# A change to a kernel

A Trainium2 kernel in raw Bass. Each change is traced through the code before it is run; then its result is given, and at the end why.

## The inputs

From the reference program:

~~~python
D_MODEL = 1024
BATCH = 1
SEQ = 512
DEPTH = 1
GRID_W = 64
CTX_LEN = 256
RET_HEADS = 4
RET_DK = 128
RET_DV = 128
RET_CHUNK = 128
GLA_HEADS = 4
GLA_DK = 64
GLA_DV = 128
GLA_RANK = 16
GLA_TAU = 16.0
GLA_CHUNK = 64
RET_WIDTH = RET_HEADS * RET_DV
GLA_WIDTH = GLA_HEADS * GLA_DV
D_MIX = RET_WIDTH + GLA_WIDTH
D_FF = 2816
N_MOD = 9
ROPE_BASE = 10000.0
EPS = 1e-6
IN_WIDTHS = (RET_HEADS * RET_DK, RET_HEADS * RET_DK, RET_WIDTH, RET_WIDTH,
             GLA_HEADS * GLA_DK, GLA_HEADS * GLA_DK, GLA_WIDTH, GLA_WIDTH, GLA_RANK, GLA_RANK)
IN_COLS = sum(IN_WIDTHS)
IN_SPLITS = tuple(int(v) for v in np.cumsum(IN_WIDTHS)[:-1])
N_ATTN_HEADS = 8
HEAD_DIM = 64
ATTN_WIDTH = N_ATTN_HEADS * HEAD_DIM
N_RG_BLOCKS = 8
RG_WIDTH = 512
RG_BLOCK = RG_WIDTH // N_RG_BLOCKS
MIX_WIDTH = ATTN_WIDTH + RG_WIDTH
IN_COLS_2 = 3 * ATTN_WIDTH + 2 * RG_WIDTH
DILATED_PATTERNS = ((128, 1), (512, 4), (2048, 16))
BAND_BLOCK = 64
ROPE_THETA = 10000.0
CONV_WIDTH = 4
RG_C = 8.0
def setup_inputs(seed=0):
    out = dict(first_inputs(seed))
    for name, value in second_inputs(seed + 1).items():
        if name != "x":
            out[name + "_2"] = value
    return out
def setup_inputs(seed=0):
    import zlib
    import numpy as np
    out = dict(_drawn_inputs(seed))
    spreads = {}
    factors = {'norm1_w': 5.843,
     'ret_norm_w': 6.61,
     'gla_norm_w': 6.976,
     'norm3_w': 6.271,
     'rg_a_b_2': 8.0,
     'rg_x_b_2': 8.0,
     'norm_cross_g_2': 8.0,
     'norm_mem_g_2': 6.988,
     'norm_mlp_g_2': 5.491}
    for name, (base, spread) in spreads.items():
        noise = np.random.default_rng([zlib.crc32(name.encode()), seed]).standard_normal(out[name].shape)
        drawn = base * np.exp(spread * noise) if base else spread * noise
        out[name] = jnp.asarray(drawn.astype(out[name].dtype))
    for name, factor in factors.items():
        out[name] = (out[name] * factor).astype(out[name].dtype)
    return out
~~~

## The kernel

This version passes the check below. Parts that the changes do not touch are left out, as marked.

~~~python
import math
from contextlib import ExitStack
import numpy as np
import concourse.bass as bass
from concourse import mybir
P = 128
D = 1024
KC = D // P
LAT, CTX = 512, 256
TOK = LAT + CTX
HALF = TOK // 2
DFF = 2816
# ... lines 13 to 16 left out
NMOD = 9
EPS = 1e-6
RING = 4
PANEL = KC * P
# ... lines 21 to 50 left out
P_CO = P_CQ + 4
P_MLP = P_CO + 4
N_PANELS = P_MLP + 2 * DFF2 // P
# ... lines 54 to 65 stand in the diff
WIN_ALONE = 18
WIN_CONTEXT = 16
FILL = (18, 19, 20, 21)
# ... lines 69 to 74 left out
DH = 64
# ... lines 76 to 82 left out
TILES = TOK // P
LT = LAT // P
HEADS = 4
LR_COLS = 48
LR_ROWS = 112
UW = 896
LEVELS = (1, 2, 4, 8, 16, 32, 64)
MASKED = len(LEVELS)
TOP = MASKED + 2
# ... lines 92 to 99 stand in the diff
    with ExitStack() as stack:
        KB = 1024
        origin = -(-nc.sbuf_base // 64) * 64
        def at(name, cols, offset, dt=f32, rows=P):
            return nc.alloc_sbuf_tensor_at(name, [rows, cols], dt, offset=origin + offset)
        R_RAW, R_HI, R_LO, R_XL, R_XC, R_H, R_G = 0, 16 * KB, 32 * KB, 48 * KB, 64 * KB, 72 * KB, 120 * KB
        R_TMP, R_ADA, R_VEC = 168 * KB, 180 * KB, 202 * KB
# ... lines 107 to 124 left out
        up_b = at("up_b", TOK, R_TMP)
        p7s = at("p7s", HALF, R_TMP + 6 * KB)
        s3 = at("s3", 512, R_TMP + 3 * KB)
        act_a = at("act_a", 2 * TOK, R_TMP)
        prod = at("prod", 2 * TOK, R_TMP + 6 * KB)
        ada_at = (R_MORE, R_H + 6 * KB, R_H + 30 * KB, R_G + 33 * KB, R_H + 15 * KB, R_H + 39 * KB, R_G, R_G + 8 * KB)
        ada_f = [at(f"ada_f{k}", KC * ADA_COLS, ada_at[k]) for k in range(KC)]
# ... lines 132 to 142 stand in the diff
        eps_t, zero_t, row_sel = eps_zero[:, 0:1], eps_zero[:, 1:2], eps_zero[:, 2:4]
        head_rms = at("head_rms", 2 * LT, R_VEC + 2336)
        rms = at("rms", LT + TILES, R_VEC + 5952)
        v_sum = at("v_sum", TILES * HEADS, R_VEC + 4992)
# ... lines 147 to 153 stand in the diff
        gg = at("gg", HEADS * LAT, R_G + 28 * KB)
        gf = at("gf", 2 * TOK, R_G + 36 * KB)
        gb = at("gb", 2 * TOK, R_G + 42 * KB)
        rv = at("rv", LT * 512, R_ADA)
        gv = at("gv", LT * 512, R_ADA + 8 * KB)
        gq = at("gq", 2 * LAT, R_ADA + 16 * KB)
# ... lines 160 to 186 left out
        s_gla = at("s_gla", 2 * TILES * LAT, R_G)
        ctx_k = [at(f"ctx_k{hp}", 2 * CTX, R_G + (12 + 12 * hp) * KB) for hp in range(2)]
        q_lv = at("q_lv", 2 * LAT, R_ADA)
        k_lv = at("k_lv", 2 * LAT, R_ADA + 4 * KB)
        d_lv = at("d_lv", 4 * LAT, R_H + 32 * KB)
        cum = at("cum", 4 * LAT, R_H + 40 * KB)
# ... lines 193 to 202 stand in the diff
        ru = at("ru", 4 * LAT, R_G + 24 * KB)
        ry = at("ry", 4 * LAT, R_G + 32 * KB)
        ck = at("ck", HEADS * CTX, R_G + 40 * KB)
        cv = at("cv", 2 * 512, R_G + 44 * KB)
        cs_in = at("cs_in", 2 * LAT, R_ADA)
        pos_i = at("pos_i", LAT, R_ADA + 4 * KB, i32)
        angle = at("angle", LAT, R_ADA + 6 * KB)
        turns = at("turns", LAT, R_ADA + 8 * KB)
        cs2 = at("cs2", 2 * LAT, R_TMP + 8 * KB)
        mem_sq = at("mem_sq", KC * CTX, R_ADA + 10 * KB)
        mem_sum = at("mem_sum", CTX, R_ADA + 18 * KB)
# ... lines 214 to 220 stand in the diff
        prob_b = at("prob_b", P_BUFS // 2 * LAT, R_XC)
        stat = at("stat", 3 * P_BUFS, R_ADA + 16 * KB)
        inv_diag = at("inv_diag", P_BUFS * P, R_ADA + 17 * KB)
        prob_t = [[at("prob_t00", LT * LAT, R_H + 32 * KB), at("prob_t01", LT * LAT, R_ADA)],
                  [at("prob_t10", LT * LAT, R_G + 24 * KB), at("prob_t11", LT * LAT, R_G + 32 * KB)]]
        uc = at("uc", 4 * LAT, R_ADA)
        rg_sb = at("rg_sb", 16 * P, R_ADA + 8 * KB)
# ... lines 228 to 232 left out
        ps = stack.enter_context(nc.psum_tensor("ps", [P, 8 * 512], f32))
        def bank(b, n=512, c0=0):
            return ps[:, b * 512 + c0:b * 512 + c0 + n]
        sems = {}
        def sem(name):
            sems[name] = stack.enter_context(nc.semaphore(name))
            return sems[name]
        raw_ready = [sem(f"raw_ready{s}") for s in range(RING)]
        hi_done, lo_done, panel_done = sem("hi_done"), sem("lo_done"), sem("panel_done")
        ada_ready = [sem(f"ada_ready{s}") for s in range(ADA_RING)]
# ... lines 243 to 249 stand in the diff
        condt_loaded, condt_ready, ada_mods = sem("condt_loaded"), sem("condt_ready"), sem("ada_mods")
        act_chain, dve_chain = sem("act_chain"), sem("dve_chain")
        mods_ready = sem("mods_ready")
        silu_done, up_evac, ghi_done, g_ready, down_evac = (sem(n) for n in ("silu_done", "up_evac", "ghi_done", "g_ready", "down_evac"))
        sq_ready, sum_done, stats_ready, root_ready, diag_ready, rstd_ready, xn_ready, hhi_done, h_ready = (
            sem(n) for n in ("sq_ready", "sum_done", "stats_ready", "root_ready", "diag_ready", "rstd_ready", "xn_ready", "hhi_done",
                             "h_ready"))
        out_done = sem("out_done")
        small_loaded = sem("small_loaded")
        mem_loaded, pos_loaded, win2_evac, cs_arg, cs_ready, rope2_done, bias_loaded, rg_loaded, cq_evac = (
            sem(n) for n in ("mem_loaded", "pos_loaded", "win2_evac", "cs_arg", "cs_ready", "rope2_done", "bias_loaded", "rg_loaded", "cq_evac"))
        a_scores, a_max, a_exp, a_prob, a_trans, a_copied, a_values = (
            sem(n) for n in ("a_scores", "a_max", "a_exp", "a_prob", "a_trans", "a_copied", "a_values"))
        rg_conv, rg_gates, rg_sig, rg_la, rg_exp, rg_v, rg_root, rg_hid = (
            sem(n) for n in ("rg_conv", "rg_gates", "rg_sig", "rg_la", "rg_exp", "rg_v", "rg_root", "rg_hid"))
        ls_exp, lsig_ready = sem("ls_exp"), sem("lsig_ready")
        lr_lo_done = sem("lr_lo_done")
        lr_split, lr_pe, lr_act, gate_act, gate_dve = (sem(n) for n in ("lr_split", "lr_pe", "lr_act", "gate_act", "gate_dve"))
        win_evac, rope_loaded, rope_done, u_loaded, masks_loaded = (
            sem(n) for n in ("win_evac", "rope_loaded", "rope_done", "u_loaded", "masks_loaded"))
        decay_made, exp_ready, s_ready, s_evac, pv_done = (sem(n) for n in ("decay_made", "exp_ready", "s_ready", "s_evac", "pv_done"))
        o_ready, o_copied, osq_ready, var_ready, oroot_ready, o_scaled, ohi_done, mix_ready = (
            sem(n) for n in ("o_ready", "o_copied", "osq_ready", "var_ready", "oroot_ready",
                             "o_scaled", "ohi_done", "mix_ready"))
        means_ready, rows_ready = sem("means_ready"), sem("rows_ready")
        mem_squared, mem_summed, mem_stats, mem_root, mem_inverse, mem_hi, mem_ready = (
            sem(n) for n in ("mem_squared", "mem_summed", "mem_stats", "mem_root", "mem_inverse", "mem_hi", "mem_ready"))
        lat_rows, gelu_done = sem("lat_rows"), sem("gelu_done")
        cum_ready, hdiag_ready, spread_ready = sem("cum_ready"), sem("hdiag_ready"), sem("spread_ready")
        rv_copied = sem("rv_copied")
        pair_rows = sem("pair_rows")
        last_ready = sem("last_ready")
        keys_ready = sem("keys_ready")
        h32_done, t_sums, t_rounded, t_ready, t4_rounded, t4_ready = (
            sem(n) for n in ("h32_done", "t_sums", "t_rounded", "t_ready", "t4_rounded", "t4_ready"))
        s_made, s_hi, s_lo, prod_done, seeded, x_silu, b_made, p1_made, g1_rounded, out_half = (
            sem(n) for n in ("s_made", "s_hi", "s_lo", "prod_done", "seeded", "x_silu", "b_made", "p1_made", "g1_rounded", "out_half"))
        qk_copied, v_centred = sem("qk_copied"), sem("v_centred")
        d_ready, x_ready, qk_ready, unit_ready, unit_dve, unit_act, ctx_arg, ctx_exp = (
            sem(n) for n in ("d_ready", "x_ready", "qk_ready", "unit_ready", "unit_dve", "unit_act", "ctx_arg", "ctx_exp"))
# ... lines 290 to 300 left out
        def apart_means():
            return ps[:, :].rearrange("p (t n) -> p t n", n=2 * 512)[:, :, 512:513].rearrange("p t o -> p (t o)")
# ... lines 303 to 312 left out
        def vcol(name, j=0, n=1):
            return vec[:, VEC_AT[name] + j:VEC_AT[name] + j + n]
# ... lines 315 to 334 left out
        norms = [Norm(0, TOK, (sc(0), sc(1)), (md(0, 0), md(1, 0))),
                 Norm(1, TOK, (sc(2), sc(3)), (md(0, 3), md(1, 3))),
                 Norm(2, LAT, (sc(4),), (md(0, 6),)),
                 Norm(3, LAT, (vc("final_norm_w"),), None, True),
                 Norm(4, LAT, (sc(0),), None),
                 Norm(5, LAT, (vc("norm_cross_g_2"),), None),
# ... lines 341 to 343 left out
        def hidden_groups():
            f, rows = 0, []
            f = FF
            for layer, (p0, T, sizes, gated) in ((1, (P_FFN2, LAT, FF_GROUPS, True)), (2, (P_MLP, LAT, (8,) * 4, False))):
                p, o = p0, L1_OUTS + (KC, 6 * KC)[layer - 1]
                for n, g in enumerate(sizes):
                    n_up = (2 if gated else 1) * g
                    rows.append(dict(layer=layer, n=n, T=T, g=g, gated=gated, p_up=p, p_down=p + n_up, f0=f, o0=o, last=n == len(sizes) - 1))
                    p += n_up + KC
                    f += g
                    o += KC
# ... lines 355 to 360 stand in the diff
            return L1_OUTS + {1: 0, 2: 1, 3: 4, 4: 4, 5: 5, 6: 6, 7: 10}[n] * KC
        def pair_group(m):
# ... lines 363 to 395 left out
        SELF = attention_items(8, aq, ak, av, DH, LAT, 0, 0, 12)
# ... lines 397 to 423 left out
            return 4 * ((u + 1) % 2) + 2 * a
        def scores_of(a):
# ... lines 426 to 431 stand in the diff
                h = slice(e * KC // 2 * CTX, (e + 1) * KC // 2 * CTX)
# ... lines 433 to 448 stand in the diff
                    sp.wait_ge(ada_used, ada_rows(k - ADA_RING + 1))
                sp.dma_start(ada_w[:, j * D:(j + 1) * D], ada_t[k]).then_inc(ada_ready[j], 16)
            def first_panel(p):
                s = p % RING
                if p >= RING:
                    sp.wait_ge(lo_done, p - RING + 1)
                    sp.dma_start(raw[:, s * PANEL:(s + 1) * PANEL], panels[p]).then_inc(raw_ready[s], 16)
# ... lines 456 to 459 left out
            first_panel(L1_DOWN[0])
            first_panel(L1_DOWN[0] + 1)
# ... lines 462 to 467 stand in the diff
                p0 = L1_DOWN[n] if kind == "d" else pair_panel(n)
                for p in range(p0, p0 + (4 if kind == "d" else 2)):
# ... lines 470 to 476 left out
            with sp.Fori(P_WIN // RING, N_PANELS // RING) as i:
                for s in range(RING):
                    sp.wait_ge(lo_done, (i - 1) * RING + s + 1)
                    sp.dma_start(raw[:, s * PANEL:(s + 1) * PANEL],
                                 panels[ds(i * RING + s, 1)].rearrange("a p n -> (a p) n")).then_inc(raw_ready[s], 16)
            for kc in range(KC):
                sp.wait_ge(xn_ready, norms[7].xn0 + kc + 1)
                sp.dma_start(out[0, :, kc * LAT:(kc + 1) * LAT], x_lat[:, kc * LAT:(kc + 1) * LAT]).then_inc(out_done, 16)
            sp.wait_ge(out_done, 16 * KC)
        @block.gpsimd
        def _(pool):
# ... lines 488 to 505 left out
            pool.memset(ones_k[:, :], 1.0 / D).then_inc(consts, 1)
            pool.memset(eps_t, EPS).then_inc(consts, 1)
# ... lines 508 to 546 left out
        def _(act):
            chain = [0]
            def link(ins):
                chain[0] += 1
                ins.then_inc(act_chain, 1)
                act.wait_ge(act_chain, chain[0])
            def round_panel(s, turn, p_done=None):
                act.wait_ge(raw_ready[s], turn * 16)
                if p_done is not None:
                    act.wait_ge(panel_done, done(p_done))
                sl = slice(s * PANEL, (s + 1) * PANEL)
                act.activation(whi[:, sl], raw[:, sl], ACT.Copy).then_inc(hi_done, 1)
            def round_ahead(p0, i, c):
                q = p0 + c + 2
                round_panel(q % RING, i + (q // RING + 1), i * RING + (q - RING))
            def square(m, kc):
                if m.n == 0:
# ... lines 564 to 572 stand in the diff
            def scaled_hi(m, kc):
                act.wait_ge(down_evac, x_final(m.n) + kc + 1)
                act.activation(split_of(m)[0][:, kc * LAT:(kc + 1) * LAT], x_lat[:, kc * LAT:(kc + 1) * LAT], ACT.Copy,
                               scale=m.A[0](kc)).then_inc(hhi_done, 1)
            def late_root(m):
                act.wait_ge(stats_ready, m.n + 1)
                act.activation(rms[:, 0:LT], bank(1, LT), ACT.Sqrt, bias=eps_t).then_inc(root_ready, 1)
            def square_both(kc):
                if kc >= 2:
                    act.wait_ge(sum_done, 3 * (KC - 1) + 2 * (kc - 1))
                x = x_lat[:, kc * LAT:(kc + 1) * LAT]
                plain, scaled = (act_a[:, 0:LAT], prod[:, TOK:TOK + LAT]) if kc == 0 else (a[:, 0:LAT] for a in squares)
                act.activation(plain, x, ACT.Square).then_inc(sq_ready, 1)
                act.activation(scaled, x, ACT.Square, scale=vcol("final_norm_w", kc)).then_inc(sq_ready, 1)
# ... lines 587 to 589 left out
            def memory_root():
                act.wait_ge(mem_stats, 1)
                act.activation(mem_rms[:, :], bank(7, 2), ACT.Sqrt, bias=eps_t).then_inc(mem_root, 1)
            def memory_hi():
                for kc in range(KC):
                    act.activation(h_hi[:, KC * LAT + kc * CTX:KC * LAT + (kc + 1) * CTX], x_ctx[:, kc * CTX:(kc + 1) * CTX], ACT.Copy,
                                   scale=vcol("norm_mem_g_2", kc)).then_inc(mem_hi, 1)
            def mix_root():
                act.wait_ge(means_ready, 1)
                act.activation(rms[:, 0:2 * LT], rms[:, 0:2 * LT], ACT.Sqrt).then_inc(root_ready, 2)
# ... lines 600 to 602 left out
            def norm_parts(m):
                act.wait_ge(stats_ready, m.n + 1)
                act.activation(rms[:, 0:TILES], bank(4, TILES), ACT.Sqrt, bias=eps_t).then_inc(root_ready, 1)
                for j, (_, n, c0, _) in enumerate(m.segs()):
# ... lines 607 to 611 left out
                    if j == 0:
                        round_panel((P_WIN + 3) % RING, (P_WIN + 3) // RING + 1, P_WIN - 1)
                        split_gates()
            def split_gates():
                act.wait_ge(small_loaded, 64)
                raw_parts = lr_raw[:, :].rearrange("p (k c) -> p k c", c=LR_COLS)
                act.activation(lr_parts[:, :, LR_COLS:64], raw_parts[:, :, 16:32], ACT.Copy)
# ... lines 619 to 631 stand in the diff
                    act.wait_ge(xn_ready, m.xn0 + kc + 1)
                    b = (kc % 2) * TOK
                    for j, (_, n, c0, _) in enumerate(m.segs()):
                        o = h_hi[:, m.at(kc, c0):m.at(kc, c0) + n]
                        if m.B is None:
                            ins = act.activation(o, prod[:, b + c0:b + c0 + n], ACT.Copy)
                        else:
# ... lines 639 to 652 stand in the diff
            def hidden_up(G):
                T, cols = G["T"], token_cols(G["T"])
                per_f = 2 if G["gated"] else 1
                f_per = RING // per_f
                def hidden(i, early=False):
                    for u in range(f_per):
                        if not (early and u == 0):
# ... lines 660 to 664 left out
                        if not G["gated"]:
                            act.wait_ge(up_evac, f + 3)
                            act.activation(prod[:, b:b + T], act_a[:, b:b + T], ACT.Square)
                            act.activation(g_hi[:, ds(fo, T)], act_a[:, b:b + T], ACT.Square).then_inc(ghi_done, 1)
# ... lines 669 to 675 left out
                        act.activation(g_hi[:, ds(fo, T)], prod[:, b:b + T], ACT.Copy).then_inc(ghi_done, 1)
                apart = G["n"] == 0 and G["layer"] == 2
# ... lines 678 to 681 left out
            def first_rounded(f):
                act.wait_ge(panel_done, done(2 * f))
                act.wait_ge(up_evac, f + 2)
                act.activation(columns_of(act_a, 0, TOK), outputs(4 * (f % 2), TOK), ACT.Silu).then_inc(silu_done, 1)
# ... lines 686 to 689 left out
                act.activation(g1_hi[:, f * TOK:(f + 1) * TOK], prod[:, 0:TOK], ACT.Copy).then_inc(ghi_done, 1)
# ... lines 691 to 798 left out
            def head_root(j):
                act.wait_ge(var_ready, j + 1)
                c = j % 2 * LT
                act.activation(head_rms[:, c:c + LT], bank(4, LT, c), ACT.Sqrt, bias=eps_t, scale=float(D // P)).then_inc(oroot_ready, 1)
# ... lines 803 to 820 left out
            def gate_unit(n):
# ... lines 822 to 826 left out
                for b in range(2):
                    ins = act.activation(y[:, b * HALF:(b + 1) * HALF], bank(1 + 4 * hp + 2 * b, HALF), ACT.Identity,
                                         bias=vcol(("gla_gate_b_f", "gla_gate_b_b")[d], hp))
# ... lines 830 to 947 left out
            def context_factors(hp):
# ... lines 949 to 954 left out
                act.activation(x[:, LAT:2 * LAT], suf[:, :], ACT.Exp).then_inc(x_ready, 1)
            def factors(hp, u):
# ... lines 957 to 960 left out
                act.activation(v[:, :, 1, :], v[:, :, 1, :], ACT.Exp).then_inc(x_ready, 1)
# ... lines 962 to 998 left out
            def pair_root(hp):
                act.wait_ge(var_ready, HEADS + hp + 1)
                act.activation(head_rms[:, :], bank(NORM_BANKS[0], 2 * LT), ACT.Sqrt, bias=eps_t, scale=float(D // P)).then_inc(oroot_ready, 1)
# ... lines 1002 to 1006 left out
            def input_projection2():
                act.wait_ge(mem_ready, 1)
                act.wait_ge(cs_arg, 1)
                act.dma_start(rg_sb[:, :], rg_w).then_inc(rg_loaded, 16)
                act.dma_start(bias_sb[:, :], window_bias).then_inc(bias_loaded, 16)
# ... lines 1012 to 1049 left out
            def rg_step(c, step):
# ... lines 1051 to 1060 left out
                elif step == 1:
                    act.wait_ge(rg_la, c + 1)
                    link(act.activation(rg_t[:, :], rg_r[:, :], ACT.Tanh))
                    act.activation(rg_r[:, :], rg_r[:, :], ACT.Exp, scale=-1.0).then_inc(rg_exp, 1)
                else:
                    act.wait_ge(rg_v, c + 1)
                    act.activation(rg_t[:, :], rg_t[:, :], ACT.Sqrt).then_inc(rg_root, 1)
# ... lines 1068 to 1072 left out
            def exponential(A, n):
# ... lines 1074 to 1081 left out
                act.activation(row, src, ACT.Exp, bias=stat[:, sl:sl + 1],
                               scale=-1.0 if A is SELF else r_cols[:, it:it + 1],
# ... lines 1084 to 1127 left out
            def cross_queries():
                for j in range(4):
                    q = P_CQ + j + 2
                    round_panel(q % RING, q // RING + 1, q - RING)
                    if j == 0:
# ... lines 1133 to 1155 stand in the diff
            first_layer()
            norm_parts(norms[1])
# ... lines 1158 to 1161 left out
            act.dma_start(x_ctx[:, :], mem_t).then_inc(mem_loaded, 16)
            act.dma_start(pos_i[:, :], positions.partition_broadcast(P)).then_inc(pos_loaded, 16)
# ... lines 1164 to 1196 left out
        def _(dve):
            chain = [0]
            def link(ins):
                chain[0] += 1
                ins.then_inc(dve_chain, 1)
                dve.wait_ge(dve_chain, chain[0])
            def ada_products(k, w, rows, rows_done):
                for r in range(rows):
                    dve.wait_ge(ada_used, rows_done + r)
                    dve.scalar_tensor_tensor(out=ada_prod[:, :], in0=w, scalar=1.0, in1=cond_b[:, r * D:(r + 1) * D], op0=ALU.mult,
                                             op1=ALU.mult, accum_out=mods[:, r * NMOD * KC + k:r * NMOD * KC + k + 1]).then_inc(ada_used, 1)
# ... lines 1208 to 1218 left out
            def add_squares(m, kc):
                if kc == KC - 1 and m.apart:
                    dve.sem_inc(sum_done, 1)
                    return
                dve.wait_ge(sq_ready, m.n * KC + kc + 1)
                if kc >= 2:
                    dve.wait_ge(sum_done, m.n * (KC - 1) + kc - 1)
                dve.tensor_tensor(act_a[:, 0:m.T], act_a[:, 0:m.T], squares[kc % 2][:, 0:m.T], ALU.add).then_inc(sum_done, 1)
            def add_both(kc):
                dve.wait_ge(sq_ready, 3 * KC + 2 * kc + 2)
                if kc >= 2:
                    dve.wait_ge(sum_done, 3 * (KC - 1) + 2 * (kc - 1))
                dve.tensor_tensor(act_a[:, 0:LAT], act_a[:, 0:LAT], squares[0][:, 0:LAT], ALU.add).then_inc(sum_done, 1)
                dve.tensor_tensor(prod[:, TOK:TOK + LAT], prod[:, TOK:TOK + LAT], squares[1][:, 0:LAT], ALU.add).then_inc(sum_done, 1)
            def token_factors(m):
                if m.n == 4:
                    dve.wait_ge(stats_ready, 5)
                    link(dve.tensor_scalar(rms[:, 0:LT], bank(5, LT), EPS, None, ALU.add))
                    dve.scalar_tensor_tensor(rms[:, LT:2 * LT], rms[:, 0:LT], EPS, bank(5, LT, LT), ALU.mult, ALU.add)\
                        .then_inc(means_ready, 1)
                    dve.wait_ge(root_ready, 5)
                    dve.reciprocal(rms[:, 0:2 * LT], rms[:, 0:2 * LT]).then_inc(diag_ready, 2)
                    return
                n = m.T // P
                dve.wait_ge(root_ready, m.n + 1)
                if m.n == 5:
                    link(dve.reciprocal(rms[:, 0:n], rms[:, 0:n]))
                    dve.tensor_scalar(r_cols[:, 0:LT], rms[:, 0:n], float(P) ** -0.5, None, ALU.mult)
                    link(dve.tensor_scalar(r_cols[:, LT:2 * LT], rms[:, 0:n], -float(P) ** -0.5, None, ALU.mult))
                    return
                dve.reciprocal(rms[:, 0:n], rms[:, 0:n]).then_inc(diag_ready, 1)
# ... lines 1250 to 1254 left out
            def norm_parts(m):
                token_factors(m)
                dve.wait_ge(rstd_ready, m.spreads + 1)
                for j, (xs, n, c0, _) in enumerate(m.segs()):
                    for kc in range(KC + 1):
# ... lines 1260 to 1263 left out
                        if kc > 0:
# ... lines 1265 to 1269 left out
                            dve.scalar_tensor_tensor(h_lo[:, sl], prod[:, b:b + n], m.B[j](k), h_hi[:, sl].bitcast(f32), ALU.add, ALU.subtract)\
# ... lines 1271 to 1274 left out
            def low_gates():
                dve.wait_ge(lr_split, 1)
# ... lines 1277 to 1289 stand in the diff
                        for j, (xs, n, c0, _) in enumerate(m.segs()):
                            o = xs[:, kc * n:(kc + 1) * n] if m.last else prod[:, b + c0:b + c0 + n]
# ... lines 1292 to 1309 left out
            def modulation(k):
                both = mods[:, :].rearrange("p (r m) -> p r m", r=2)
                bias = vcol("ada_b", 0, 2 * KC)[:, k:k + KC + 1:KC].rearrange("p (o q) -> p o q", o=1).broadcast_to([P, 2, 2])
                dve.wait_ge(ada_mods, k + 1)
                dve.tensor_tensor(both[:, :, k:k + KC + 1:KC], bank(5, 4, 4 * k).rearrange("p (q r) -> p r q", r=2), bias, ALU.add)\
                    .then_inc(mods_ready, 1)
                dve.wait_ge(mods_ready, k + 1)
                link(dve.scalar_tensor_tensor(scales[:, 0:2 * KC].rearrange("p (j c) -> p j c", j=2)[:, :, k], both[:, :, KC + k], 1.0,
                                              vcol("norm1_w", k).broadcast_to([P, 2]), ALU.add, ALU.mult))
# ... lines 1319 to 1333 left out
            def final_rows():
                dve.wait_ge(rstd_ready, 5)
                for kc in range(KC):
                    x = x_lat[:, kc * LAT:(kc + 1) * LAT]
                    dve.scalar_tensor_tensor(x, x, vcol("final_norm_w", kc), bank(3), ALU.mult, ALU.mult).then_inc(xn_ready, 1)
            def hidden_up(G):
                T, cols = G["T"], token_cols(G["T"])
                per_f = 2 if G["gated"] else 1
                f_per = RING // per_f
                with dve.Fori(0, G["g"] // f_per) as i:
                    for u in range(f_per):
# ... lines 1345 to 1350 left out
                        if G["gated"]:
                            dve.tensor_tensor(columns_of(prod, b, T), columns_of(act_a, b, T), outputs(4 * u + 2, T), ALU.mult).then_inc(up_evac, 1)
# ... lines 1353 to 1374 left out
            def first_output(f):
# ... lines 1376 to 1378 left out
                dve.tensor_tensor(columns_of(prod, 0, TOK), columns_of(act_a, 0, TOK), outputs(4 * (f % 2) + 2, TOK), ALU.mult).then_inc(up_evac, 1)
                dve.wait_ge(ghi_done, f + 1)
                sl = slice(f * TOK, (f + 1) * TOK)
                dve.tensor_tensor(g1_lo[:, sl], prod[:, 0:TOK], g1_hi[:, sl].bitcast(f32), ALU.subtract).then_inc(g_ready, 1)
# ... lines 1383 to 1431 left out
            def second_norm_vectors():
                dve.wait_ge(ada_used, ada_rows(NMOD * KC))
# ... lines 1434 to 1507 left out
            def hidden_down(G):
                T = G["T"]
# ... lines 1510 to 1838 left out
            def attention(A):
                if A is SELF:
                    dve.wait_ge(bias_loaded, 16)
                scale = float(A["dk"]) ** -0.5
                for n in range(A["n"] + 1):
# ... lines 1844 to 1859 left out
                    if n >= 1:
# ... lines 1861 to 1865 left out
                        if A is SELF:
                            dve.tensor_scalar(inv_diag[:, sl * P:(sl + 1) * P], ident[:, :], inv, None, ALU.mult).then_inc(a_prob, 1)
# ... lines 1868 to 1888 left out
                link(dve.tensor_scalar(o, u_in, w[2], vcol("conv_b_2", c), ALU.mult, ALU.add))
# ... lines 1890 to 1919 left out
                dve.tensor_tensor(o_lo[:, sl], ru[:, c * LAT:(c + 1) * LAT], o_hi[:, sl].bitcast(f32), ALU.subtract).then_inc(mix_ready, 1)
            dve.sem_inc(up_evac, 2)
# ... lines 1922 to 1935 stand in the diff
            input_projection()
            retention()
# ... lines 1938 to 1978 left out
        def _(pe):
# ... lines 1980 to 2009 left out
            def late_stats(m):
                pe.wait_ge(sum_done, (m.n + 1) * (KC - 1))
                if m.n == 4:
# ... lines 2013 to 2015 left out
                    ins.then_inc(stats_ready, 2)
# ... lines 2017 to 2019 left out
                ins.then_inc(stats_ready, 1)
# ... lines 2021 to 2040 left out
            def spread(out, c):
                return pe.transpose(out, rms[:, c:c + 1].broadcast_to([P, P]), ident[:, :])
# ... lines 2043 to 2049 stand in the diff
                    for t in range(LT):
                        ins = pe.matmul(bank(2 * t + 1, 1), squares[(KC - 1) % 2][:, t * P:(t + 1) * P], ones_k[:, 0:1],
                                        start=False, stop=True)
                ins.then_inc(stats_ready, 1)
# ... lines 2054 to 2061 left out
            def modulation_rows(k):
                pe.wait_ge(ada_loaded[k], 16)
                for kc in range(KC):
                    j = kc % 4
                    ins = pe.matmul(ps[32 * j:32 * j + 32, 4 * 512 + k % 2 * ADA_COLS:4 * 512 + (k % 2 + 1) * ADA_COLS], cond_w[:, kc * 32:(kc + 1) * 32],
                                    ada_f[k][:, kc * ADA_COLS:(kc + 1) * ADA_COLS], start=kc < 4, stop=kc >= 4)
                ins.then_inc(ada_rows_done, 1)
            def modulation_columns(k):
                pe.wait_ge(ada_copied, k + 1)
                if k:
                    pe.wait_ge(mods_ready, k)
# ... lines 2073 to 2092 stand in the diff
                        pe.wait_ge(h_ready, kc + 1)
                        w = slice(c * PANEL + kc * P, c * PANEL + (kc + 1) * P)
                        for j, (wt, a) in enumerate(((whi, h_hi), (whi, h_lo), (wlo, h_hi))):
                            for b, c0, n in halves(TOK):
                                ins = pe.matmul(bank(2 * c + b, n), wt[:, w], a[:, hidden_at(kc, c0):hidden_at(kc, c0) + n],
# ... lines 2098 to 2105 stand in the diff
                    if part:
                        pe.wait_ge(lo_done, s + 1)
# ... lines 2108 to 2279 left out
            def project(n, b0, last_use):
                kind, first, n_p = WIN[n]
                T = TOK if kind in ("rk", "gk") else LAT
# ... lines 2283 to 2640 left out
def shape_tables():
# ... lines 2642 to 2645 left out
    for p, d in enumerate(rotary_order(2, 32)):
        pos = (tok // 64) if d < 64 else (tok % 64)
        angle[p] = pos * np.float32(freqs[d % 32])
        sign[p] = -1.0 if d % 64 < 32 else 1.0
    rope_grid = np.concatenate([np.cos(angle), sign * np.sin(angle)], axis=1)
    p = np.arange(P)[:, None]
    u_tab = np.arange(UW)[None, :] - 384 - p
    i = np.arange(P)[None, :]
# ... lines 2654 to 2660 stand in the diff
    pp = np.array([[inv_freq[d % 32], -1.0 if d < 32 else 1.0] for d in order], np.float32)
    i, j = np.arange(LAT)[:, None], np.arange(LAT)[None, :]
    times = sum(((i - j) % dil == 0) & (abs(i - j) <= window // 2) for window, dil in ((128, 1), (512, 4), (2048, 16)))
    bias = np.where(times > 0, np.log(np.maximum(times, 1)) * DH ** 0.5, -1e30)
    bias = bias.reshape(LT, P, LAT).transpose(1, 0, 2).reshape(P, LT * LAT)
    return {"rope_pp_h": pp, "window_bias": bias.astype(np.float32)}
def kernel(**inputs):
# ... lines 2668 to 2671 left out
    def columns(a):
        return a.reshape(-1, P).T
    a = {k: np.asarray(v) for k, v in inputs.items()}
    vecs = np.zeros((P, N_VEC), np.float32)
# ... lines 2676 to 2680 left out
    panels = np.zeros((N_PANELS, P, PANEL), np.float32)
    at = [0]
# ... lines 2683 to 2757 left out
    rg_w = np.zeros((P, 2, 2, 4, P), np.float32)
    for z in range(2):
        for g, name in enumerate(("rg_a_w_2", "rg_x_w_2")):
            for n in range(8):
                r = slice(64 * (n % 2), 64 * (n % 2) + 64)
                rg_w[r, z, g, n // 2, r] = a[name][0, z, n]
    cond = np.concatenate([a["c"][0], a["c_ctx"]])
    lr_w, gate_w = np.zeros((P, KC, LR_COLS), np.float32), np.zeros((LR_ROWS, 512), np.float32)
    for d, name in enumerate(("gla_gate_w_f", "gla_gate_w_b")):
        lr_w[:, :, 32 * d:32 * d + 16] = w[:, 3584 + 16 * d:3600 + 16 * d].reshape(KC, P, 16).transpose(1, 0, 2)
        for r in (32 * d, 64 + 32 * d):
# ... lines 2769 to 2787 stand in the diff
        "rg_w": rg_w.reshape(P, 16 * P),
    }
    nc = bacc.Bacc("TRN2", target_bir_lowering=False, num_devices=1, dynamic_dma_scratch_size=1024)
    args = [nc.dram_tensor(n, v.shape, mybir.dt.from_np(v.dtype), kind="ExternalInput").ap() for n, v in arrays.items()]
    out = nc.dram_tensor("out", (1, P, KC * LAT), mybir.dt.float32, kind="ExternalOutput").ap()
    build(nc, *args, out)
# ... lines 2794 to 2796 left out
~~~

## The check

Each version is built for the chip and then run in the instruction-level simulator with its race detector on. The run must end, and the outputs must be finite and agree with the reference within bounds. A version can fail by a data race, a semaphore race, a deadlock, NaN or inf, wrong values, a read of memory that it has not written, or a refusal by the build. The simulator fills memory that was never written with NaN and refuses most reads of bytes that still belong to an earlier tile.

## Change 1, to the kernel above

~~~diff
--- before.py
+++ after.py
@@ -54,12 +54,13 @@
 assert all(p % RING == 0 for p in (P_WIN, P_WOUT, P_FFN2, P_WIN2, P_WOUT2, P_CQ, P_CO, P_MLP, N_PANELS))
 VEC_WIDTHS = dict(norm1_w=8, norm2_w=8, norm3_w=8, final_norm_w=8, norm_mix_g_2=8, norm_cross_g_2=8, norm_mem_g_2=8,
                   norm_mlp_g_2=8, norm_final_g_2=8, ada_b=72, ret_norm_w=4, gla_norm_w=4, gla_gate_b_f=2,
-                  gla_gate_b_b=2, conv_b_2=4, conv_w_2=16, rg_a_b_2=8, rg_x_b_2=8, rg_lambda_2=8)
+                  gla_gate_b_b=2, conv_b_2=4, conv_w_2=16, rg_a_b_2=8, rg_x_b_2=8)
 VEC_AT, _n = {}, 0
 for _k, _w in VEC_WIDTHS.items():
     VEC_AT[_k] = _n
     _n += _w
 N_VEC = _n
+N_EARLY = N_VEC + 16 + 128 + 16
 WIN = [("rq", 0, 1), ("rq", 1, 1), ("rq", 2, 1), ("rq", 3, 1), ("rg", 4, 1), ("rg", 5, 1), ("rg", 6, 1), ("rg", 7, 1),
        ("rk", 8, 1), ("rk", 9, 1), ("rk", 10, 1), ("rk", 11, 1), ("rv", 12, 4), ("gv", 16, 4), ("gk", 20, 1), ("gk", 21, 1),
        ("gq", 22, 1), ("gq", 23, 1), ("gg", 24, 1), ("gg", 25, 1), ("gg", 26, 1), ("gg", 27, 1)]
@@ -92,8 +93,8 @@
 UNITS = TOP + 2
 assert 2 ** TOP == LAT
 SWAP16 = [(i + 16) % 32 for i in range(32)]
-def build(nc, x_t, ctx_t, cond, ada_t, vecs, panels, lr_w, gate_w, decays, rope_grid, u_tab, level_masks, diag2, ident_h,
-          ada_p, cond_t, mem_t, positions, rope_pp_h, window_bias, rg_w, out):
+def build(nc, x_t, ctx_t, cond, ada_t, early_h, panels, lr_w, gate_w, rope_grid, u_tab, level_masks, diag2,
+          ada_p, mem_t, positions, rope_pp_h, window_bias, rg_w, out):
     f32, f32r, bf16, i32 = mybir.dt.float32, mybir.dt.float32r, mybir.dt.bfloat16, mybir.dt.int32
     ACT, ALU, AX = mybir.ActivationFunctionType, mybir.AluOpType, mybir.AxisListType
     ds = bass.ds
@@ -132,11 +133,12 @@
         ada_row = [at(f"ada_row{b}", ADA_COLS, R_G + (16 + b) * KB) for b in range(2)]
         ada_w = at("ada_w", ADA_RING * D, R_ADA)
         cond_b = at("cond_b", 2 * D, R_ADA + 12 * KB)
-        cond_s = at("cond_s", 2 * KC, R_ADA + 21 * KB)
         cond_w = at("cond_w", 32 * KC, R_ADA + 20 * KB)
         ada_prod = at("ada_prod", D, R_ADA + 20 * KB, bf16)
-        vec = at("vec", N_VEC, R_VEC)
-        mods = at("mods", 2 * NMOD * KC, R_VEC + 800)
+        early = at("early", N_EARLY, R_VEC)
+        vec, lsig = early[:, 0:N_VEC], early[:, N_VEC:N_VEC + 16]
+        ident, cond_s = early[:, N_VEC + 16:N_VEC + 16 + P], early[:, N_VEC + 16 + P:N_EARLY]
+        mods = at("mods", 2 * NMOD * KC, R_VEC + 5120)
         scales = at("scales", 5 * KC, R_VEC + 1408)
         gates = at("gates", 4 * KC, R_VEC + 1664)
         eps_zero = at("eps_zero", 4, R_VEC + 1792)
@@ -147,7 +149,6 @@
         ones_k = at("ones_k", P, R_VEC + 1824)
         lr_raw = at("lr_raw", KC * LR_COLS, R_VEC + 2368)
         gate_sb = [at("gate_sb_f", 256, R_VEC + 3904, rows=LR_ROWS), at("gate_sb_b", 256, R_MORE + 13824, rows=LR_ROWS)]
-        ident = at("ident", P, R_VEC + 5440)
         rq = at("rq", HEADS * LAT, R_G)
         rk = at("rk", HEADS * TOK, R_G + 8 * KB)
         rg = at("rg", HEADS * LAT, R_G + 20 * KB)
@@ -193,10 +194,9 @@
         suf = at("suf", LAT, R_TMP + 8 * KB)
         masks = at("masks", 7 * P, R_XC, i32)
         diag2_sb = at("diag2_sb", P, R_XC + 3584)
-        lsig = at("lsig", 16, R_VEC + 1568)
         nlsig_both = at("nlsig_both", 8, R_VEC + 1632)
         nlsig, lsig_ctx = nlsig_both[:, 0:4], nlsig_both[:, 4:8]
-        ls_tmp = at("ls_tmp", 4 * 16, R_TMP + 11 * KB + 512)
+        ls_tmp = at("ls_tmp", 4 * 16, R_ADA + 21 * KB)
         aq = at("aq", 4 * LAT, R_G)
         ak = at("ak", 4 * LAT, R_G + 8 * KB)
         av = at("av", LT * 512, R_G + 16 * KB)
@@ -214,7 +214,7 @@
         mem_rms = at("mem_rms", 2, R_VEC + 5088)
         r_mem = at("r_mem", CTX, R_ADA + 21 * KB)
         r_lat = at("r_lat", LAT, R_TMP + 4 * KB)
-        rope_decay = at("rope_decay", 6, R_VEC + 1376)
+        rope_decay = at("rope_decay", 6, R_VEC + 1568)
         rope_pp, nlsig_ctx = rope_decay[:, 0:2], rope_decay[:, 2:6]
         bias_sb = at("bias_sb", LT * LAT, R_MORE)
         prob_a = at("prob_a", P_BUFS // 2 * LAT, R_ADA + 8 * KB)
@@ -243,7 +243,7 @@
         ada_used = sem("ada_used")
         x_loaded = [sem("x_loaded0"), sem("x_loaded1")]
         vec_loaded, cond_loaded, consts = sem("vec_loaded"), sem("cond_loaded"), sem("consts")
-        first_loaded, sel_ready = sem("first_loaded"), sem("sel_ready")
+        sel_ready = sem("sel_ready")
         cond_ready = sem("cond_ready")
         ada_loaded = [sem(f"ada_loaded{kc}") for kc in range(KC)]
         ada_rows_done, ada_copied = sem("ada_rows_done"), sem("ada_copied")
@@ -355,6 +355,7 @@
             return rows
         GROUPS = hidden_groups()
         squares = [prod[:, 0:TOK], act_a[:, TOK:2 * TOK]]
+        first_squares = [a[:, b * TOK:(b + 1) * TOK] for a in (act_a, prod) for b in range(2)]
         def ada_rows(k):
             return 2 * min(k, ADA_BOTH) + max(k - ADA_BOTH, 0)
         def x_final(n):
@@ -426,6 +427,7 @@
             return s_gla[:, a * TILES * LAT:(a + 1) * TILES * LAT].rearrange("p (j i) -> p j i", j=TILES)
         @block.sync
         def _(sp):
+            sp.dma_start(early[:, :], early_h).then_inc(vec_loaded, 16)
             for e in range(2):
                 h = slice(e * KC // 2 * LAT, (e + 1) * KC // 2 * LAT)
                 sp.dma_start(x_lat[:, h], x_t[:, h]).then_inc(x_loaded[e], 16)
@@ -433,16 +435,12 @@
                 sp.dma_start(x_ctx[:, h], ctx_t[:, h]).then_inc(x_loaded[e], 16)
             for k in range(KC):
                 sp.dma_start(ada_f[k][:, :], ada_p[k]).then_inc(ada_loaded[k], 16)
-                if k == 1:
+                if k == 0:
                     for s in range(2):
                         sp.dma_start(raw[:, s * PANEL:(s + 1) * PANEL], panels[s]).then_inc(raw_ready[s], 16)
             for s in range(2, RING):
                 sp.dma_start(raw[:, s * PANEL:(s + 1) * PANEL], panels[s]).then_inc(raw_ready[s], 16)
             sp.dma_start(cond_b[:, :], cond.partition_broadcast(P)).then_inc(cond_loaded, 16)
-            sp.dma_start(lr_raw[:, :], lr_w).then_inc(small_loaded, 16)
-            for d in range(2):
-                sp.dma_start(gate_sb[d][:, :], gate_w[:, d * 256:(d + 1) * 256]).then_inc(small_loaded, 16)
-            sp.dma_start(rope_pp[:, :], rope_pp_h).then_inc(small_loaded, 16)
             def ada_load(k):
                 j = (k - ADA_PE) % ADA_RING
                 if k >= ADA_PE + ADA_RING:
@@ -462,6 +460,10 @@
             ada_load(ADA_PE + 7)
             first_panel(L1_DOWN[0] + 2)
             first_panel(L1_DOWN[0] + 3)
+            sp.dma_start(lr_raw[:, :], lr_w).then_inc(small_loaded, 16)
+            for d in range(2):
+                sp.dma_start(gate_sb[d][:, :], gate_w[:, d * 256:(d + 1) * 256]).then_inc(small_loaded, 16)
+            sp.dma_start(rope_pp[:, :], rope_pp_h).then_inc(small_loaded, 16)
             late = []
             for st in STAGES[L1_SIZES[0] + 1:]:
                 kind, n = st
@@ -564,9 +566,11 @@
                     act.wait_ge(x_loaded[kc // (KC // 2)], 32)
                 else:
                     act.wait_ge(down_evac, x_final(m.n) + kc + 1)
-                if kc >= 3:
+                if m.n == 0 and kc >= 4:
+                    act.wait_ge(sum_done, kc - 3)
+                elif m.n and kc >= 3:
                     act.wait_ge(sum_done, m.n * (KC - 1) + kc - 2)
-                buf = act_a[:, 0:TOK] if kc == 0 else squares[kc % 2]
+                buf = first_squares[kc % 4] if m.n == 0 else act_a[:, 0:TOK] if kc == 0 else squares[kc % 2]
                 for xs, n, c0, _ in m.segs():
                     ins = act.activation(buf[:, c0:c0 + n], xs[:, kc * n:(kc + 1) * n], ACT.Square)
                 ins.then_inc(sq_ready, 1)
@@ -619,13 +623,16 @@
                 act.activation(lr_parts[:, :, 0:LR_COLS], raw_parts, ACT.Copy).then_inc(lr_split, 1)
             def norm(m):
                 act.wait_ge(stats_ready, m.n + 1)
-                means = apart_means() if m.apart else bank(5, m.T // P, 64)
-                act.activation(rms[:, 0:m.T // P], means, ACT.Sqrt, bias=eps_t).then_inc(root_ready, 1)
                 if m.n == 0:
+                    act.activation(rms[:, 0:4], ps[:, 0:4 * 512].rearrange("p (t n) -> p t n", n=512)[:, :, 0], ACT.Sqrt, bias=eps_t)
+                    act.activation(rms[:, 4:TILES], ps[:, 6 * 512:8 * 512].rearrange("p (t n) -> p t n", n=512)[:, :, 0], ACT.Sqrt, bias=eps_t)\
+                        .then_inc(root_ready, 1)
                     modulation_row(0)
+                    round_panel(1, 1)
                     modulation_row(1)
-                    round_panel(0, 1)
-                    round_panel(1, 1)
+                else:
+                    means = apart_means() if m.apart else bank(5, m.T // P, 64)
+                    act.activation(rms[:, 0:m.T // P], means, ACT.Sqrt, bias=eps_t).then_inc(root_ready, 1)
                 if m.last:
                     return
                 for kc in range(KC):
@@ -639,14 +646,13 @@
                             ins = act.activation(o, prod[:, b + c0:b + c0 + n], ACT.Identity, bias=m.B[j](kc))
                     ins.then_inc(hhi_done, 1)
                     if m.n == 0:
+                        if kc + 2 < KC:
+                            modulation_row(kc + 2)
                         for j, (_, n, c0, _) in enumerate(m.segs()):
                             ins = act.activation(h32[kc][:, c0:c0 + n], prod[:, b + c0:b + c0 + n], ACT.Identity, bias=m.B[j](kc))
                         ins.then_inc(h32_done, 1)
-                    if m.n == 0 and kc + 2 < KC:
-                        modulation_row(kc + 2)
-                if m.n == 0:
-                    round_panel(2, 1)
-                    round_panel(3, 1)
+                    if m.n == 0 and kc in (KC - 3, KC - 2):
+                        round_panel(kc - 3, 1)
             def modulation_row(k):
                 act.wait_ge(ada_rows_done, k + 1)
                 act.activation(ada_row[k % 2][:, :], bank(4, ADA_COLS, k % 2 * ADA_COLS), ACT.Copy).then_inc(ada_copied, 1)
@@ -1133,23 +1139,16 @@
                         late_root(norms[5])
                     act.wait_ge(panel_done, done(P_CQ + j))
                     act.activation(aq[:, j * LAT:(j + 1) * LAT], bank(2 * j), ACT.Copy).then_inc(cq_evac, 1)
-            act.dma_start(cond_s[:, :], cond_t).then_inc(condt_loaded, 16)
-            act.dma_start(vec[:, :], vecs).then_inc(vec_loaded, 16)
-            act.dma_start(lsig[:, 0:8], decays.partition_broadcast(P)).then_inc(first_loaded, 16)
-            act.dma_start(ident[:, :], ident_h).then_inc(first_loaded, 16)
-            act.preload_act_table_set("exp_and_others")
             act.wait_ge(vec_loaded, 16)
-            act.wait_ge(first_loaded, 32)
-            link(act.activation(lsig[:, 8:16], vcol("rg_lambda_2", 0, 8), ACT.Copy))
-            link(act.activation(ls_tmp[:, 0:16], lsig[:, :], ACT.Abs))
-            act.activation(ls_tmp[:, 0:16], ls_tmp[:, 0:16], ACT.Exp, scale=-1.0).then_inc(ls_exp, 1)
-            act.wait_ge(condt_loaded, 16)
             act.wait_ge(consts, 4)
             act.activation(cond_w[:, :].rearrange("p (k c) -> p k c", c=32)[:, :, 0:2], cond_s[:, :].rearrange("p (k r) -> p k r", r=2),
                            ACT.Silu).then_inc(condt_ready, 1)
+            link(act.activation(ls_tmp[:, 0:16], lsig[:, :], ACT.Abs))
+            act.activation(ls_tmp[:, 0:16], ls_tmp[:, 0:16], ACT.Exp, scale=-1.0).then_inc(ls_exp, 1)
             act.preload_act_table_set("sqrt_and_others")
             for kc in range(KC):
                 square(norms[0], kc)
+            round_panel(0, 1)
             norm(norms[0])
             act.wait_ge(cond_loaded, 16)
             act.activation(cond_b[:, :], cond_b[:, :], ACT.Silu).then_inc(cond_ready, 1)
@@ -1277,13 +1276,14 @@
                 raw_parts = lr_raw[:, :].rearrange("p (k c) -> p k c", c=LR_COLS)
                 dve.tensor_tensor(lr_parts[:, :, 64:LR_ROWS], raw_parts, lr_parts[:, :, 0:LR_COLS].bitcast(f32), ALU.subtract).then_inc(lr_lo_done, 1)
             def norm(m):
-                if m.n:
-                    token_factors(m)
+                token_factors(m)
+                if m.n == 0:
+                    modulation(0)
                 dve.wait_ge(rstd_ready, m.spreads + 1)
                 for kc in range(KC + 1):
                     if kc < KC:
                         b = (kc % 2) * TOK
-                        if m.n == 0:
+                        if m.n == 0 and kc:
                             modulation(kc)
                         if m.n == 0 and kc >= 2:
                             dve.wait_ge(h32_done, kc - 1)
@@ -1922,14 +1922,10 @@
             dve.sem_inc(g_ready, 2)
             dve.sem_inc(down_evac, KC)
             dve.wait_ge(vec_loaded, 16)
-            dve.wait_ge(first_loaded, 32)
             dve.tensor_reduce(out=row_sel, in_=ident[:, :].rearrange("p (j c) -> p c j", c=32)[:, 0:2, :], axis=AX.X, op=ALU.add)\
                 .then_inc(sel_ready, 1)
             log_sigmoids()
             dve.sem_inc(ada_used, 2 * ADA_PE)
-            for kc in range(1, KC):
-                add_squares(norms[0], kc)
-            token_factors(norms[0])
             norm(norms[0])
             first_layer()
             norm_parts(norms[1])
@@ -2043,7 +2039,7 @@
             def norm_means(m):
                 pe.wait_ge(sum_done, (m.n + 1) * (KC - 1))
                 for t in range(m.T // P):
-                    out = bank(2 * t + 1, 1) if m.apart else bank(5, 1, 64 + t) if m.n == 0 else bank(4, 1, t)
+                    out = bank(2 * t + 1, 1) if m.apart else bank(4, 1, t)
                     ins = pe.matmul(out, act_a[:, t * P:(t + 1) * P], ones_k[:, 0:1], start=True, stop=not m.apart)
                 if m.apart:
                     pe.wait_ge(sq_ready, (m.n + 1) * KC)
@@ -2073,20 +2069,31 @@
                 for q in range(2):
                     ins = pe.matmul(bank(5, 2, 4 * k + 2 * q), ada_row[k % 2][:, q * P:(q + 1) * P], row_sel, start=True, stop=True)
                 ins.then_inc(ada_mods, 1)
+            def first_sums(kc):
+                pe.wait_ge(sq_ready, kc + 1)
+                for t in range(TILES):
+                    ins = pe.matmul(bank(t if t < 4 else t + 2, 1), first_squares[kc % 4][:, t * P:(t + 1) * P], ones_k[:, 0:1],
+                                    start=kc == 0, stop=kc == KC - 1)
+                ins.then_inc(stats_ready if kc == KC - 1 else sum_done, 1)
             def head():
                 pe.wait_ge(consts, 4)
+                for kc in range(KC // 2):
+                    first_sums(kc)
                 pe.wait_ge(condt_ready, 1)
                 modulation_rows(0)
-                norm_means(norms[0])
-                pe.wait_ge(first_loaded, 32)
+                for kc in range(KC // 2, KC):
+                    first_sums(kc)
                 norm_spread(norms[0])
                 pe.wait_ge(sel_ready, 1)
                 modulation_columns(0)
                 modulation_rows(1)
                 modulation_columns(1)
+                modulation_rows(2)
                 for kc in range(KC):
+                    if kc and kc + 3 < KC:
+                        modulation_rows(kc + 3)
                     if kc + 2 < KC:
-                        modulation_rows(kc + 2)
+                        modulation_columns(kc + 2)
                     for c in range(2):
                         if kc == 0:
                             pe.wait_ge(lo_done, c + 1)
@@ -2098,8 +2105,8 @@
                                                 start=kc == 0 and j == 0, stop=kc == KC - 1 and j == 2)
                         if kc == KC - 1:
                             ins.then_inc(panel_done, 1)
-                        if c == 0 and kc + 2 < KC:
-                            modulation_columns(kc + 2)
+                    if kc == 0:
+                        modulation_rows(3)
             def rounded_first(s, cols, at_):
                 pe.wait_ge(hi_done, s + 1)
                 for part, (wt, acts) in enumerate(((whi, (h_hi, h_lo)), (wlo, (h_hi,)))):
@@ -2654,7 +2661,7 @@
     level_masks = np.concatenate([((p // (2 * h) == i // (2 * h)) & (p // h != i // h)) for h in LEVELS], axis=1)
     return {"rope_grid": rope_grid.astype(np.float32), "u_tab": u_tab.astype(np.float32),
             "level_masks": level_masks.astype(np.int32), "diag2": (2.0 * np.eye(P)).astype(np.float32),
-            "ident": np.eye(P, dtype=np.float32)}
+            }
 def window_tables():
     inv_freq = np.float32(10000.0) ** (-np.arange(32, dtype=np.float32) / np.float32(32))
     order = rotary_order(1, 32) * 2
@@ -2769,19 +2776,20 @@
             gate_w[r:r + 16, 256 * d:256 * d + 256] = a[name][0]
     ada_p = a["ada_w"][0][:, :ADA_PE * P].reshape(KC, P, 2, KC, P).transpose(3, 1, 0, 2, 4)
     ada_p = np.ascontiguousarray(ada_p).reshape(KC, P, KC * ADA_COLS)
+    decays = np.concatenate([a["ret_decay_f"][0], a["ret_decay_b"][0]])
+    early = np.concatenate([vecs, np.broadcast_to(decays, (P, 8)), columns(a["rg_lambda_2"]), np.eye(P, dtype=np.float32),
+                            cond.reshape(2, KC, P).transpose(2, 1, 0).reshape(P, 2 * KC)], axis=1).astype(np.float32)
     arrays = {
         "x_t": feature_major(a["x"][0]),
         "ctx_t": feature_major(a["ctx"][0]),
         "cond": cond,
         "ada_t": np.ascontiguousarray(a["ada_w"][0].T.reshape(NMOD * KC, P, D)),
-        "vecs": vecs,
+        "early_h": early,
         "panels": panels,
         "lr_w": lr_w.reshape(P, KC * LR_COLS),
         "gate_w": gate_w,
-        "decays": np.concatenate([a["ret_decay_f"][0], a["ret_decay_b"][0]]),
         **shape_tables(),
         "ada_p": ada_p,
-        "cond_t": np.ascontiguousarray(cond.reshape(2, KC, P).transpose(2, 1, 0).reshape(P, 2 * KC)),
         "mem_t": feature_major(a["mem_2"][0]),
         "positions": np.ascontiguousarray(a["positions_2"][0]),
         **window_tables(),
~~~

### Trace

1. Hunks in order.
 - `rg_lambda_2` leaves VEC_WIDTHS; N_EARLY is added.
 - `build` loses `vecs`, `decays`, `ident_h` and `cond_t`, and gains `early_h`.
 - `early` holds vec, lsig, ident and cond_s. `mods` moves to R_VEC+5120, `rope_decay` to +1568, `ls_tmp` to R_ADA+21 KB.
 - Semaphore `first_loaded` is removed. `first_squares` has four buffers.
 - SP loads `early` first, panels 0 and 1 after ada_f0, and the small weights later.
 - ACT: the waits in `square`, the roots, and the places of `modulation_row` and `round_panel` change.
 - DVE: `add_squares` for norm 0 is removed, and `modulation(0)` moves up.
 - PE: `first_sums` uses banks 0-3, 6, 7; the order of `modulation_rows` (bank 4) and `modulation_columns` (bank 5) changes.
 - Host: `early` is packed.

2. Space. N_VEC: nine norms of 8 = 72, ada_b gives 144, the next four give 156, conv gives 176, the two rg biases give 192. N_EARLY = 192+16+128+16 = 352 columns = 1408 bytes, exactly up to `scales` at +1408. Scales end at 1568; rope_decay takes 1568..1592, before nlsig_both at 1632. Mods take 5120..5696, partly the old ident; rms starts at 5952. Mem_rms ends at 5096. Tensors in the omitted allocation lines cannot be compared with 5120..5440.

3. Host packing: 192 + 8 + 8 + 128 + 16 = 352, in the order of the slices. The loop that fills `vecs` is left out.

4. Does `ls_tmp` meet its neighbours? It spans 21 KB..21.25 KB of R_ADA. Cond_w is 1024 bytes from 20 KB and ends there. Ada_prod covers 20..22 KB, but DVE writes it in `ada_products`, which needs cond_b, and ACT signals `cond_ready` only after its `norm(norms[0])`, which waits for DVE's `xn_ready`, behind `log_sigmoids()`. The move also frees prod[TOK:2*TOK], now a square buffer. Closed.

5. Loads. ACT and DVE both wait `vec_loaded, 16`. PE used to wait first_loaded before the transposes with ident. Now the last `first_sums` feeds stats_ready, ACT's root, then DVE's reciprocal, `.then_inc(diag_ready, 1)`. DVE had waited vec_loaded before that. The wait inside `norm_spread` is left out, but rms needs one in any case. `sel_ready` covers row_sel.

6. Squares. Trips 0 to 3 write act_a[0], act_a[768], prod[0], prod[768]. Trip 4 waits `sum_done, kc - 3` = 1, the PE read of buffer 0. Trip 7 waits 4, the read of buffer 3. PE increments sum_done seven times and then stats_ready once. That gives the old total KC-1 = 7, so later thresholds hold. PE's `sq_ready, kc + 1` covers each read.

7. Sums in PSUM. Tiles 0..3 use banks 0..3, tiles 4 and 5 use banks 6 and 7, with `start=kc == 0`. Only one group is open per bank. `modulation_rows(0)` between them clears bits in bank 4 only. The roots read column 0 of those six banks after stats_ready, and ACT is strict FIFO, so root_ready on the second suffices. Panel matmuls into banks 0..3 come after h_ready, downstream of that root.

8. Does the new order deadlock? PE runs rows 0, columns 0, rows 1, columns 1, rows 2. Columns(1) wants `mods_ready, 1`, from DVE's modulation(0), ahead of the rstd wait; it needs only columns(0). In trip 0, columns(2) wants ada_copied 3 (ACT trip 0, rows 2 already issued) and mods_ready 2 (DVE trip 1). Rows(3) follows trip 0's matmuls, needing h_ready 1, and ACT has issued hhi 0 before it wants rows(3). Middle trip 3: rows(6), columns(5); ACT trip 3 wants rows(5), issued in PE trip 2. Trip 4 issues rows(7); trip 5 issues columns(7). No cycle appears.

9. Are ada_row and ada_f reused safely? ACT row(4) overwrites ada_row[0], read by columns(2). It waits ada_rows_done 5, and rows(4) follows columns(2) on PE. Row(5) waits rows(5), after columns(3). The bytes are ordered. Ada_f1 at R_H+6 KB is read by rows(1), before ACT copies row(1) and enters the h_hi loop. The layout of `m.at` and h32 is left out.

10. Is bank 4 itself ordered? `modulation_rows(k)` waits only `ada_loaded[k]` and writes `4 * 512 + k % 2 * ADA_COLS`. ACT's `modulation_row(k)` reads `bank(4, ADA_COLS, k % 2 * ADA_COLS)` after `ada_rows_done, k + 1`. Each half is 256 fp32, so both halves share one 2 KiB bank. In the old order columns(k), with `ada_copied, k + 1`, stood before rows(k+1), so no write met a read.

11. New order, same places. Rows(3) comes at the end of trip 0, after columns(2) waited ada_copied 3: safe. Trip 1 then starts with `if kc and kc + 3 < KC: modulation_rows(kc + 3)`, which is rows(4), before `modulation_columns(3)` waits ada_copied 4. Once rows(3) finishes, ada_rows_done is 4 and ACT may read columns 256..511 of bank 4 on all partitions. Meanwhile PE writes columns 0..255 of the same bank on partitions 32j..32j+31, j = 0..3, so every quadrant. The wait passed last, h_ready 1, says nothing of ACT row(3), which comes in ACT's trip 1. Nothing orders the two.

12. The pattern repeats: rows(5) in trip 2 against the copy of row 4, rows(6) against row 5, rows(7) against row 6. The bytes never overlap: rows(5) reuses row 3's half after ada_copied 4. It is purely a bank collision. The Trainium skill's PSUM page says a TensorE write and a ScalarE read in one bank and quadrant raise PSUM_COLLISION, even at disjoint columns. The kernel guards bank 5 this way: columns(k) writes distinct columns 4k yet waits `mods_ready, k`.

13. Remaining places. Round_panel(kc-3) at kc 5 and 6 takes panels 2 and 3, keeping hi_done in panel order. The later small loads keep small_loaded at 64, and the visible `split_gates` waits 64. Silu into cond_w waits consts 4 and vec_loaded.

14. Weighing: sums, space and progress hold on the printed lines. One fault stands, the unordered PE write and ACT read of bank 4 from rows(4) on. Values would probably stay right in a simulator that looks only at bytes, and this is the main doubt. The forecast is a race report for bank 4.

Verdict before the run: it fails with a data race (chance of passing: 32 in 100).

### Result

The version failed with a data race.

~~~text
PsumBankConflict: PSUM bank conflict (core 0): Activation READ(ps) and the earlier PE WRITE(ps) both use PSUM bank 4, partitions 0-31, and nothing orders them: the earlier instruction is PE instruction #109 and engine Activation is only synchronized with PE instructions through #104.
Prior Instruction I-7553 :  PE Matmult out=[dt.float32@ps_set+2048:[[4096, 32], [1, 256]]] in=[dt.float32@ada_f4_91_set+1024:[[2048, 128], [1, 256]], dt.float32@cond_w_99_set+128:[[256, 128], [1, 32]]] start_tensor_calc=False stop_tensor_calc=True tile_size=(128, 32) tile_position=(0, 0) 
Current Instruction I-1028 : ACT Activation wait:S[ada_rows_done]>=4 out=[dt.float32@ada_row1_96_set:[[256, 128], [1, 256]]] in=[dt.float32@ps_set+2304:[[4096, 128], [1, 256]], 0, 1, 0] func=ActivationFunctionType.Copy  update:S[ada_copied]++1
~~~

## Trying a fix

Step 11 found it: the PE write from `ada_f4` is rows(4), and the Activation waiting `ada_rows_done` >= 4 into `ada_row1` copies row 3, both in bank 4. Each later rows(k) must follow `ada_copied` >= k, which columns(k-1) already waits for; swapping the two calls covers step 12 too.

~~~diff
--- before.py
+++ after.py
@@ -2091,8 +2091,8 @@
                 modulation_rows(2)
                 for kc in range(KC):
+                    if kc + 2 < KC:
+                        modulation_columns(kc + 2)
                     if kc and kc + 3 < KC:
                         modulation_rows(kc + 3)
-                    if kc + 2 < KC:
-                        modulation_columns(kc + 2)
                     for c in range(2):
                         if kc == 0:
~~~

Rows(4) to rows(7) now follow a wait for the previous row's copy, so bank 4 is never written under a read. No cycle arises: the copy in ACT trip t needs rows(t+2), issued in PE trip t-1 or earlier, and DVE's `modulation(t+1)` needs columns(t+1), issued one trip before. Counts and space stay the same. The risk is a second fault hidden after this point, in the left-out allocations near `mods` or in the later small loads. Chance of passing: 85 in 100.

The patched version passed the check.

The run confirms that nothing else in change 1 trips the check; the patched version was not run on a chip. The patch cures the fault: the wait inside `modulation_columns` now precedes each later `modulation_rows`. It gives up only rows(kc + 3) running beside the copy of row kc + 2, and holds those rows behind `mods_ready` as well. Rows 3 issued after trip 0 and the early first sums stay.

## Why change 1 failed

The rule comes from the message and from the Trainium skill's PSUM page: two engines need an order between them in one bank and quadrant, even at disjoint columns. Before the change, columns(k) always stood ahead of rows(k + 1), and its copy-done wait protected the bank.

A chip would be harmed too whenever the accesses overlap in time: the run returns status 1004, and colliding reads mostly return wrong data.

The trace in hindsight. The forecast was right. Step 11 decided it, with step 10 supplying the shared bank; step 12 rightly calls it a bank collision without byte overlap.

One detail in step 11 is false: "The wait passed last, h_ready 1". After that wait PE also passes `ada_loaded[3]` in rows(3) and `ada_loaded[4]` in rows(4). Both count DMAs that SP issued before any wait of its own, so the missing order stands.

The result settles step 14's doubt whether the simulator looks only at bytes: it reports bank conflicts. Since the patched version passes with just the two calls swapped, what steps 2, 3, 5 and 9 left open about left-out lines closes for the simulator. The verdict did not rest on those lines.

To carry over. When PE calls are reordered for overlap, list the waits inside each moved helper: a copy-done wait in one call may be what keeps the next call's matmul out of a PSUM bank whose other half another engine is still reading.
